# Transformer layer: gated delta rule, attention, memory cross-attention and MLP

A Trainium2 kernel in Tile, and a series of changes to it. Each change is traced through the code, then its result is given.

The kernel computes one layer for 256 tokens of width 2048: a gated delta-rule mixer and an eight-head attention side by side, a cross-attention to memory, and a squared-ReLU MLP. `Stream` walks `plan` in order, loads each weight block on the sync queue and splits it into a high and a low part, and `a_tile`, `a_group` and `b_group` take these units with `ws.next()` and accumulate three matmuls per k-tile in PSUM. Smaller work is written as generators in `bg`; each turn of a weight loop ends with `tick()`, which advances each generator to its next `yield`, so the code order interleaves them with the large matmuls. TensorE keeps this code order under `manual_schedule`, while dependencies recorded on tiles order the engines and queues. Buffers are tags with a fixed number of slots, such as `mm` and `ax` in PSUM and `vo`, `t1` and `t3` in SBUF, and a slot passes on when the last access to its tile is done.

## The inputs

The reference program's inputs, by name, type and shape:

~~~text
x: float32 [1, 256, 2048]
mem: float32 [1, 256, 2048]
pre_mix_norm: float32 [1, 2048]
w_in: float32 [1, 2048, 7184]
conv_w: float32 [1, 4, 3072]
a_log: float32 [1, 8]
dt_bias: float32 [1, 8]
gdn_norm_w: float32 [1, 128]
w_out: float32 [1, 2048, 2048]
post_mix_norm: float32 [1, 2048]
pre_mem_norm: float32 [1, 2048]
mem_kv_norm: float32 [1, 2048]
w_mq: float32 [1, 2048, 512]
w_mk: float32 [1, 2048, 512]
w_mv: float32 [1, 2048, 512]
w_mo: float32 [1, 512, 2048]
post_mem_norm: float32 [1, 2048]
pre_mlp_norm: float32 [1, 2048]
w_up: float32 [1, 2048, 8192]
w_down: float32 [1, 8192, 2048]
post_mlp_norm: float32 [1, 2048]
~~~

## The kernel

This version passes the check below.

~~~python
from contextlib import ExitStack
import concourse.bass as bass
import concourse.tile as tile
from concourse import mybir
from concourse._compat import with_exitstack
F32 = mybir.dt.float32
F32R = mybir.dt.float32r
I32 = mybir.dt.int32
AF = mybir.ActivationFunctionType
OP = mybir.AluOpType
AX = mybir.AxisListType
PSUM = bass.MemoryType.PSUM
DRAM = bass.MemoryType.DRAM
P = 128
T = 256
D = 2048
KT = 16
H = 8
HM = 4
EPS = 1e-6
QS = 128.0 ** -0.5
NEG = -1e30
RSQ = float(0x5F3759DF)
GH = 4 * (32 * T + 32)
NRAW, NHI, NLO, AHEAD = 3, 4, 4, 3
@with_exitstack
def layer(ctx, tc, xT, xn, memT, memn, cols, wab, win, wout, wmq, wmk, wmv, wmo, wup, wdn, wpost, out):
    nc = tc.nc
    V, S, G, TE = nc.vector, nc.scalar, nc.gpsimd, nc.tensor
    cp = ctx.enter_context(tc.tile_pool(name="cp", bufs=1))
    wp = ctx.enter_context(tc.tile_pool(name="wp", bufs=1))
    ap_ = ctx.enter_context(tc.tile_pool(name="act", bufs=1))
    sm = ctx.enter_context(tc.tile_pool(name="sm", bufs=1))
    ps = ctx.enter_context(tc.tile_pool(name="ps", bufs=1, space=PSUM))
    dr = ctx.enter_context(tc.tile_pool(name="dr", bufs=1, space=DRAM))
    def mm(o, l, r, start=True, stop=True, skip=False):
        TE.matmul(o, l, r, start=start, stop=stop, skip_group_check=skip)
    class Stream:
        def __init__(s, plan):
            s.units, s.done, s.pos, s.raw = [], [], 0, {}
            for n, (src, a, fine) in enumerate(plan):
                step = 1 if fine else a // 2
                s.units += [(n, src, a, k, step, fine) for k in range(0, a, step)]
        def emit(s):
            n, src, a, k, step, fine = s.units[len(s.done)]
            v = src.rearrange("p (a c) -> p a c", a=a)
            c = v.shape[2]
            if k == 0:
                s.raw[n] = wp.tile([P, a, c], F32, tag="wraw", name="wraw", bufs=NRAW)
                if not fine:
                    nc.sync.dma_start(s.raw[n], v)
            r = s.raw[n][:, k:k + step]
            if fine:
                nc.sync.dma_start(r, v[:, k:k + step])
            hi = wp.tile([P, step, c], F32R, tag="whi", name="whi", bufs=NHI)
            S.activation(hi, r, AF.Copy)
            lo = wp.tile([P, step, c], F32R, tag="wlo", name="wlo", bufs=NLO)
            V.tensor_tensor(lo, r, hi.bitcast(F32), OP.subtract)
            s.done.append([(hi[:, i], lo[:, i]) for i in range(step)])
        def next(s):
            while len(s.done) < min(s.pos + 1 + AHEAD, len(s.units)):
                s.emit()
            s.pos += 1
            u = s.done[s.pos - 1]
            s.done[s.pos - 1] = None
            return u
    bg = []
    def tick():
        for g in list(bg):
            if next(g, bg) is bg:
                bg.remove(g)
    def drain():
        while bg:
            tick()
    def mmps():
        return ps.tile([P, 512], F32, tag="mm", name="mm", bufs=4)
    def aux():
        return ps.tile([P, 512], F32, tag="ax", name="ax", bufs=3)
    def three(o, whi, wlo, act, k, first, last):
        mm(o, whi, act[0][k], start=first, stop=False)
        mm(o, whi, act[1][k], start=False, stop=False)
        mm(o, wlo, act[0][k], start=False, stop=last)
    def a_tile(act):
        o = mmps()[:, :T]
        k = 0
        while k < KT:
            for w in ws.next():
                three(o, *w, act, k, k == 0, k == KT - 1)
                k += 1
            tick()
        return o
    def a_group(act, order, pre=None):
        o = [mmps()[:, :T] for _ in range(4)]
        n = 0
        while n < KT:
            if pre:
                pre(n)
            for w in ws.next():
                for c in range(4):
                    cs = slice(c * P, (c + 1) * P)
                    three(o[c], w[0][:, cs], w[1][:, cs], act, order[n], n == 0, n == KT - 1)
                n += 1
            tick()
        return o
    def b_group(act, kts, last=False):
        o = [mmps() for _ in range(2)]
        def run(t, units, k):
            s = slice(t * P, (t + 1) * P)
            for w in units:
                kt = kts[k]
                f, l = k == 0, k == len(kts) - 1
                mm(o[t], act[0][kt][:, s], w[0], start=f, stop=False)
                mm(o[t], act[0][kt][:, s], w[1], start=False, stop=False)
                mm(o[t], act[1][kt][:, s], w[0], start=False, stop=l)
                k += 1
        k = 0
        while k < len(kts):
            w = ws.next()
            if last and k + 2 * len(w) == len(kts):
                w = w + ws.next()
            for t in range(2):
                run(t, w, k)
            k += len(w)
            tick()
        return o
    def rsqrt(y, a, tmp, half):
        V.tensor_scalar(y.bitcast(I32), a.bitcast(I32), -0.5, RSQ, OP.mult, OP.add)
        V.tensor_scalar(half, a, -0.5, None, OP.mult)
        for _ in range(3):
            V.tensor_tensor(tmp, y, y, OP.mult)
            V.tensor_tensor(tmp, tmp, half, OP.mult)
            V.scalar_tensor_tensor(y, tmp, 1.5, y, OP.add, OP.mult)
    def small(w, name):
        return sm.tile([P, w], F32, name=name, tag=name)
    def rstd_cols(ssq, name):
        r, a = small(2, name), small(2, "rsa")
        V.tensor_scalar(a, ssq, 1.0 / D, EPS, OP.mult, OP.add)
        rsqrt(r, a, small(2, "rst"), small(2, "rsh"))
        return r
    def row_bcast(r, name):
        dg = sm.tile([P, 2, P], F32, tag="diag", name="dg")
        pb = aux()
        for t in range(2):
            V.tensor_scalar(dg[:, t], ident, r[:, t:t + 1], None, OP.mult)
        for t in range(2):
            mm(pb[:, t * P:(t + 1) * P], ones, dg[:, t])
        b = sm.tile([P, T], F32, tag=name, name=name)
        S.activation(b, pb[:, :T], AF.Copy)
        return b
    def col_sum(sq, name):
        pc = aux()
        for t in range(2):
            mm(pc[:, t:t + 1], sq[:, t * P:(t + 1) * P], ones[:, 0:1])
        return rstd_cols(pc[:, 0:2], name)
    ctx.enter_context(tc.manual_schedule(engines={mybir.EngineType.PE}))
    ident = cp.tile([P, P], F32, name="ident")
    dist = cp.tile([P, 384], F32, name="dist")
    cmask = cp.tile([P, T], F32, name="cmask")
    ones = cp.tile([P, P], F32, name="ones")
    lm = cp.tile([P, 2, P], F32, name="lm")
    cl = cp.tile([P, 6 * KT + 96 + 3], F32, name="cl")
    S.dma_start(cl, cols)
    n_pre, n_post, n_pmem, n_kv, n_pomem, n_pmlp = [cl[:, i * KT:(i + 1) * KT] for i in range(6)]
    cw = cl[:, 96:192]
    gw = cl[:, 192:193]
    alog, dtb = cl[0:H, 193:194], cl[0:H, 194:195]
    def norm_split(act, xs, wcol, k):
        S.activation(act[0][k], xs, AF.Copy, scale=wcol[:, k:k + 1])
        V.scalar_tensor_tensor(act[1][k], xs, wcol[:, k:k + 1], act[0][k].bitcast(F32), OP.mult, OP.subtract)
    def xslot(name):
        hl = [ap_.tile([P, KT, T], F32R, tag="x" + i, name=name + i) for i in "hl"]
        return [[a[:, k] for k in range(KT)] for a in hl]
    plan = [(win[i], 4, i == 0) for i in range(4)]
    plan += [(win[i], KT, False) for i in range(4, 24)]
    plan += [(win[i], 4, False) for i in range(24, 32)]
    plan += [(win[i], KT, False) for i in range(32, 56)]
    plan += [(wout[i], 4, False) for i in range(16)]
    plan += [(wmk[i], KT, False) for i in range(HM)]
    plan += [(wmq[i], KT, False) for i in range(HM)]
    plan += [(wmv[i], 4, False) for i in range(4)]
    plan += [(wmo[i], 4, False) for i in range(4)]
    for half in range(2):
        plan += [(wup[32 * half + i], 4 if half == 0 and i < 4 else KT, False) for i in range(32)]
        plan += [(wdn[32 * half + i], 4, False) for i in range(32)]
    ws = Stream(plan)
    def prep(act, src, wcol, pool, q):
        xs = pool.tile([P, 4, T], F32, tag="xs", name="xs", bufs=2)
        nc.sync.dma_start(xs, src[q])
        for k in range(4):
            norm_split(act, xs[:, k], wcol, 4 * q + k)
    def stat_load(src, pool, name):
        ssq = small(2, name + "s")
        for t in range(2):
            xr = pool.tile([P, D], F32, tag="xr", name="xr", bufs=1)
            nc.sync.dma_start(xr, src[t])
            S.activation(xr, xr, AF.Square, accum_out=ssq[:, t:t + 1])
        return ssq
    hx = xslot("x0")
    with tc.tile_pool(name="ld", bufs=1) as ld:
        ii = ld.tile([P, 384], I32, name="ii")
        fi = ld.tile([P, 384], F32, name="fi")
        G.iota(ii[:, 0:128], pattern=[[1, 128]], base=0, channel_multiplier=-1)
        G.iota(ii[:, 128:384], pattern=[[1, 256]], base=-128, channel_multiplier=-1)
        xs0 = ld.tile([P, 4, T], F32, tag="xs", name="xs0", bufs=2)
        for k in range(4):
            S.dma_start(xs0[:, k], xT[0, :, k])
        def first(n):
            if n == 0:
                for k in range(4):
                    norm_split(hx, xs0[:, k], n_pre, k)
            if n % 4 == 0 and n < 12:
                prep(hx, xT, n_pre, ld, n // 4 + 1)
            if n == 12:
                V.tensor_copy(fi, ii)
                V.tensor_scalar(ident, fi[:, 0:128], 0.0, None, OP.is_equal)
                V.memset(ones, 1.0)
        o_first = a_group(hx, list(range(KT)), first)
        r0 = rstd_cols(stat_load(xn, ld, "x0"), "x0r")
        r0b = row_bcast(r0, "x0b")
        V.tensor_scalar(dist, fi, 0.0, NEG, OP.is_gt, OP.mult)
        V.scalar_tensor_tensor(dist, fi, 0.0, dist, OP.min, OP.add)
        V.memset(cmask[:, P:], 0.0)
        V.tensor_scalar(cmask[:, :P], fi[:, 0:128], 0.0, NEG, OP.is_lt, OP.mult)
        V.memset(lm, 0.0)
        V.memset(lm[32:64, 0, 0:32], 1.0)
        V.memset(lm[96:128, 0, 64:96], 1.0)
        V.memset(lm[64:128, 1, 0:64], 1.0)
    with tc.tile_pool(name="p1", bufs=1) as p1:
        def t1(shape=None, name="t1"):
            return p1.tile(shape or [P, T], F32, tag="t1", name=name, bufs=14)
        def t3(shape, name="t3"):
            return p1.tile(shape, F32, tag="t3", name=name, bufs=7)
        xcs = [p1.tile([P, 3 + T], F32, name=f"xc{i}", tag=f"xc{i}") for i in range(3)]
        for c in xcs:
            V.memset(c[:, 0:3], 0.0)
        count = [0]
        def conv_silu2(o, ch, dst):
            c = xcs[count[0] % 3]
            count[0] += 1
            V.tensor_tensor(c[:, 3:], o, r0b, OP.mult)
            y, th = t1(), t1()
            S.activation(y, c[:, 3:3 + T], AF.Copy, scale=cw[:, 4 * ch + 3:4 * ch + 4])
            for i in (2, 1, 0):
                V.scalar_tensor_tensor(y, c[:, i:i + T], cw[:, 4 * ch + i:4 * ch + i + 1], y, OP.mult, OP.add)
            S.activation(th, y, AF.Tanh, scale=0.5)
            V.scalar_tensor_tensor(dst, th, 1.0, y, OP.add, OP.mult)
        gscr = dr.tile([1, (H + 1) * GH], F32, name="gscr")
        GA = [p1.tile([P, 2, 384], F32, name=f"ga{h}", tag=f"ga{h}") for h in range(H)]
        ssk, ssqq, sso = small(16, "ssk"), small(16, "ssqq"), small(16, "sso")
        gcc, bec = small(16, "gcc"), small(16, "bec")
        rk, brk, bvk, cc = [small(16, n) for n in ("rk", "brk", "bvk", "cc")]
        gwh = small(1, "gwh")
        gd = dr.tile([1, H * T], F32, name="gd")
        rd = dr.tile([16, P], F32, name="rd")
        ab = p1.tile([40, T], F32, name="ab")
        kqs, vo = {}, {}
        def square_sums(x, dst, h):
            sq = t1()
            S.activation(sq, x, AF.Square)
            yield
            pc = aux()
            for b in range(2):
                mm(pc[:, b:b + 1], sq[:, b * P:(b + 1) * P], ones[:, 0:1])
            V.tensor_copy(dst[:, h::H], pc[:, 0:2])
        def ab_tile():
            raw = wp.tile([P, KT, 40], F32, tag="wraw", name="abraw", bufs=NRAW)
            nc.sync.dma_start(raw, wab.rearrange("p (k c) -> p k c", k=KT))
            hi = wp.tile([P, KT, 40], F32R, tag="whi", name="abh", bufs=NHI)
            S.activation(hi, raw, AF.Copy)
            lo = wp.tile([P, KT, 40], F32R, tag="wlo", name="abl", bufs=NLO)
            V.tensor_tensor(lo, raw, hi.bitcast(F32), OP.subtract)
            o = aux()[0:40, :T]
            for k in range(KT):
                three(o, hi[:, k], lo[:, k], hx, k, k == 0, k == KT - 1)
            return o
        def decays(o):
            V.memset(ab, 0.0)
            z, bb, e = t1([H, T]), t1([40, T]), t1([H, T])
            V.tensor_tensor(z, o[0:H], r0b[0:H], OP.mult)
            V.tensor_scalar(z, z, dtb, None, OP.add)
            V.tensor_tensor(bb[32:40], o[32:40], r0b[32:40], OP.mult)
            S.activation(bb[32:40], bb[32:40], AF.Tanh, scale=0.5)
            V.tensor_scalar(ab[32:40], bb[32:40], 0.5, 0.5, OP.mult, OP.add)
            V.tensor_scalar(e, z, -1.0, None, OP.mult)
            V.tensor_tensor(e, e, z, OP.min)
            ea = small(1, "ea")[0:H]
            S.activation(ea, alog, AF.Exp)
            S.activation(e, e, AF.Exp)
            S.activation(e, e, AF.Ln, bias=1.0)
            V.scalar_tensor_tensor(z, z, 0.0, e, OP.max, OP.add)
            V.tensor_scalar(z, z, ea, -1.0, OP.mult, OP.mult)
            for b in range(2):
                s = slice(b * P, (b + 1) * P)
                V.tensor_tensor_scan(ab[0:H, s], ones[0:H, 0:P], z[:, s], 0.0, OP.mult, OP.add)
            last = small(1, "gl")[0:H]
            V.tensor_copy(last, ab[0:H, P - 1:P])
            V.tensor_scalar(ab[0:H, 0:P], ab[0:H, 0:P], last, None, OP.subtract)
            G.dma_start(gd.rearrange("o (h t) -> (o h) t", h=H), ab[0:H])
            V.tensor_scalar(gwh, gw, 0.5, None, OP.mult)
            yield
            yield
            yield
            pt = aux()
            for b in range(2):
                TE.transpose(pt[:, b * 40:(b + 1) * 40], ab[:, b * P:(b + 1) * P], ident[0:40, 0:40])
            ptv = pt[:, 0:80].rearrange("p (b c) -> p b c", b=2)
            V.tensor_copy(gcc.rearrange("p (b h) -> p b h", b=2), ptv[:, :, 0:H])
            V.tensor_copy(bec.rearrange("p (b h) -> p b h", b=2), ptv[:, :, 32:40])
        def gram(h):
            kq = kqs[h]
            qs = square_sums(kq[:, 1], ssqq, h)
            next(qs)
            gr = t1()
            G.dma_start(gr, bass.AP(tensor=gd.tensor, offset=gd.offset + h * T, ap=[[0, P], [1, T]]))
            yield
            e = t3([P, 384])
            V.scalar_tensor_tensor(e[:, 0:T], gr, gcc[:, h:h + 1], cmask, OP.subtract, OP.min)
            V.scalar_tensor_tensor(e[:, T:], gr[:, P:], gcc[:, H + h:H + h + 1], cmask[:, 0:P], OP.subtract, OP.min)
            S.activation(e, e, AF.Exp)
            yield
            next(qs, None)
            g0, g1 = aux(), aux()
            mm(g0, kq[:, 0, 0:P], kq.rearrange("p a t -> p (a t)"))
            mm(g1[:, 0:T].rearrange("p (a t) -> p a t", a=2), kq[:, 0, P:T], kq[:, :, P:T])
            ga = GA[h]
            V.tensor_tensor(ga[:, :, 0:T], g0.rearrange("p (a t) -> p a t", a=2),
                            e[:, None, 0:T].to_broadcast([P, 2, T]), OP.mult)
            V.tensor_tensor(ga[:, :, T:], g1[:, 0:T].rearrange("p (a t) -> p a t", a=2),
                            e[:, None, T:].to_broadcast([P, 2, P]), OP.mult)
            for b in range(2):
                jk = t1([P, P])
                V.scalar_tensor_tensor(jk, ga[:, 0, 256 * b:256 * b + P], 1.0, ident, OP.mult, OP.mult,
                                       accum_out=ssk[:, b * H + h:b * H + h + 1])
            for b in range(2):
                G.dma_start(bass.AP(tensor=gscr.tensor, offset=gscr.offset + h * GH + b * P, ap=[[T, P], [1, P]]),
                            ga[:, 0, 256 * b:256 * b + P])
        tr = ap_.tile([P, 2, 16, P], F32, tag="yg", name="tr")
        G.memset(tr, 0.0)
        ntb = ap_.tile([64, 2, 32, 32], F32, tag="ym", name="ntb")
        pbm = p1.tile([P, 2, 1024], F32, tag="mv", name="pbk")
        def inverse():
            ssa = small(16, "ssa")
            V.tensor_scalar(ssa, ssk, 4 * EPS, None, OP.add)
            rsqrt(rk, ssa, small(16, "sst"), small(16, "ssh"))
            V.tensor_tensor(brk, bec, rk, OP.mult)
            V.scalar_tensor_tensor(cc, brk, -1.0, rk, OP.mult, OP.mult)
            V.tensor_scalar(bvk, brk, 0.5, None, OP.mult)
            yield
            ptc = aux()
            TE.transpose(ptc[0:16, 0:P], cc, ident)
            ccr = t1([16, P])
            V.tensor_copy(ccr, ptc[0:16, 0:P])
            ccd = dr.tile([16, P], F32, name="ccd")
            G.dma_start(ccd, ccr)
            nbk, tbk = ntb[:, 0], ntb[:, 1]
            pbk = pbm[0:64].rearrange("p a b -> p (a b)")[:, 0:1024].rearrange("p (a b) -> p a b", a=32)
            cbk = small(32, "cbk")[0:64]
            G.dma_start(cbk, bass.AP(tensor=ccd.tensor, offset=ccd.offset, ap=[[32, 64], [1, 32]]))
            for b in range(2):
                G.dma_start(nbk[32 * b:32 * b + 32],
                            bass.AP(tensor=gscr.tensor, offset=gscr.offset + b * P,
                                    ap=[[32 * T + 32, 32], [T, 32], [1, 32]]))
            V.memset(tbk, 0.0)
            V.memset(tbk.rearrange("p a b -> p (a b)")[:, 0::33], 1.0)
            yield
            yield
            V.tensor_tensor(nbk, nbk, cbk[:, None, :].to_broadcast([64, 32, 32]), OP.mult)
            for i in range(31):
                n, w = 31 - i, i + 1
                pr = pbk[:, 0:n, 0:w]
                V.tensor_tensor(pr, nbk[:, i, i + 1:32].unsqueeze(2).to_broadcast([64, n, w]),
                                tbk[:, i:i + 1, 0:w].to_broadcast([64, n, w]), OP.mult)
                V.tensor_tensor(tbk[:, i + 1:32, 0:w], tbk[:, i + 1:32, 0:w], pr, OP.add)
                if i % 3 == 2:
                    yield
            V.tensor_copy(pbk, tbk.rearrange("p a b -> p b a"))
            for x, src in enumerate((tbk, pbk)):
                sc = dr.tile([64, 1024], F32, name=f"sc{x}")
                G.dma_start(sc, src.rearrange("p a b -> p (a b)"))
                for g in range(4):
                    G.dma_start(tr[32 * g:32 * g + 32, x, :, 32 * g:32 * g + 32],
                                bass.AP(tensor=sc.tensor, offset=sc.offset + 1024 * g,
                                        ap=[[32, 32], [4096, 16], [1, 32]]))
            for _ in range(6):
                yield
            bg.extend(level(j) for j in range(0, 16, 4))
            for _ in range(5):
                yield
            for h in range(H):
                bg.append(delta_out(h))
                yield
                yield
                yield
        def level(j0):
            four = lambda p: p.rearrange("p (a b) -> p a b", a=4)
            for _ in range(j0 // 4):
                yield
            for l in range(2):
                py = aux()
                y = t3([P, 4, P])
                for j in range(4):
                    b, h = divmod(j0 + j, H)
                    mm(py[:, j * P:(j + 1) * P], GA[h][:, 0, 256 * b:256 * b + P], tr[:, 0, j0 + j])
                for j in range(4):
                    V.scalar_tensor_tensor(y[:, j], py[:, j * P:(j + 1) * P], cc[:, j0 + j:j0 + j + 1], lm[:, l],
                                           OP.mult, OP.mult)
                yield
                pr = aux()
                for j in range(4):
                    mm(pr[:, j * P:(j + 1) * P], y[:, j], tr[:, 1, j0 + j])
                if l == 0:
                    pt = aux()
                    for j in range(4):
                        mm(pt[:, j * P:(j + 1) * P], tr[:, 1, j0 + j], y[:, j])
                    V.tensor_tensor(tr[:, 0, j0:j0 + 4], tr[:, 0, j0:j0 + 4], four(pt), OP.add)
                V.tensor_tensor(tr[:, 1, j0:j0 + 4], tr[:, 1, j0:j0 + 4], four(pr), OP.add)
                yield
        def delta_out(h):
            vT = vo[h]
            pv = aux()
            vp = [t1([P, P]), t1([P, P])]
            for b in range(2):
                TE.transpose(pv[:, b * P:(b + 1) * P], vT[:, b * P:(b + 1) * P], ident)
            for b in range(2):
                S.activation(vp[b], pv[:, b * P:(b + 1) * P], AF.Copy, scale=bvk[:, b * H + h:b * H + h + 1])
            yield
            u = [t1([P, P]), t1([P, P])]
            pu = aux()
            mm(pu[:, 0:P], tr[:, 1, h], vp[0])
            S.activation(u[0], pu[:, 0:P], AF.Copy)
            yield
            px = aux()
            mm(px[:, 0:P], GA[h][:, 0, P:T], u[0])
            V.scalar_tensor_tensor(vp[1], px[:, 0:P], cc[:, H + h:H + h + 1], vp[1], OP.mult, OP.add)
            yield
            pu = aux()
            mm(pu[:, 0:P], tr[:, 1, H + h], vp[1])
            S.activation(u[1], pu[:, 0:P], AF.Copy)
            yield
            po = aux()
            mm(po[:, 0:P], u[0], GA[h][:, 1, 0:P])
            mm(po[:, P:T], u[0], GA[h][:, 1, P:T], stop=False)
            mm(po[:, P:T], u[1], GA[h][:, 1, T:], start=False)
            qs = square_sums(po[:, 0:T], sso, h)
            next(qs)
            ow = p1.tile([P, T], F32, tag="vo", name="ow", bufs=H)
            S.activation(ow, po[:, 0:T], AF.Copy, scale=gwh)
            vo[h] = ow
            yield
            next(qs, None)
            if h == H - 1:
                bg.append(gate_rows())
        def gate_rows():
            a, r = small(16, "ssa"), small(16, "ror")
            V.tensor_scalar(ssqq, ssqq, 4 * EPS, P * EPS, OP.add, OP.mult)
            V.scalar_tensor_tensor(a, sso, 1.0 / P, ssqq, OP.mult, OP.add)
            rsqrt(r, a, small(16, "sst"), small(16, "ssh"))
            yield
            ptc = aux()
            TE.transpose(ptc[0:16, 0:P], r, ident)
            rr = t1([16, P])
            V.tensor_copy(rr, ptc[0:16, 0:P])
            G.dma_start(rd, rr)
            for h in range(H):
                g = t1()
                G.dma_start(g.rearrange("p (b t) -> p b t", b=2),
                            bass.AP(tensor=rd.tensor, offset=rd.offset + h * P, ap=[[0, P], [H * P, 2], [1, P]]))
                V.tensor_tensor(vo[h], vo[h], g, OP.mult)
                if h % 2:
                    yield
        for j in range(2):
            kqs[j] = t3([P, 2, T])
            conv_silu2(o_first[2 * j], 8 + j, kqs[j][:, 0])
            conv_silu2(o_first[2 * j + 1], j, kqs[j][:, 1])
        bg.append(decays(ab_tile()))
        for h in range(2, H):
            kqs[h] = t3([P, 2, T])
            conv_silu2(a_tile(hx), 8 + h, kqs[h][:, 0])
            conv_silu2(a_tile(hx), h, kqs[h][:, 1])
            if h == 2:
                bg.append(gram(0))
                tick()
                bg.append(gram(1))
            bg.append(gram(h))
        for h in range(H):
            o = a_tile(hx)
            vo[h] = p1.tile([P, T], F32, tag="vo", name="vT", bufs=H)
            conv_silu2(o, 16 + h, vo[h])
            if h == 1:
                bg.append(inverse())
        mv = p1.tile([P, 2, 1024], F32, tag="mv", name="mv")
        for c in range(2):
            o = b_group(hx, list(range(KT)))
            for t in range(2):
                S.activation(mv[:, t, 512 * c:512 * (c + 1)], o[t], AF.Copy, scale=r0[:, t:t + 1])
        ym = ap_.tile([P, 2, H, T], F32R, tag="ym", name="ym")
        def moba(h, q, k):
            pS = aux()
            mm(pS[:, 0:P], q[:, 0:P], k[:, 0:P])
            mm(pS[:, P:384], q[:, P:T], k)
            s = t3([P, 384])
            V.scalar_tensor_tensor(s, dist, 2.0 ** -(h + 1), pS[:, 0:384], OP.mult, OP.add)
            mx, su, rs = [sm.tile([P, 2], F32, tag=i, name=i, bufs=2) for i in ("mx", "su", "rs")]
            blk = (slice(0, P), slice(P, 384))
            for t in range(2):
                V.tensor_reduce(mx[:, t:t + 1], s[:, blk[t]], AX.X, OP.max, negate=True)
            for t in range(2):
                S.activation(s[:, blk[t]], s[:, blk[t]], AF.Exp, bias=mx[:, t:t + 1], accum_out=su[:, t:t + 1])
            V.reciprocal(rs, su)
            for t in range(2):
                V.tensor_scalar(s[:, blk[t]], s[:, blk[t]], rs[:, t:t + 1], None, OP.mult)
            yield
            yield
            pP = aux()
            for c in (0, P, T):
                TE.transpose(pP[:, c:c + P], s[:, c:c + P], ident)
            pt = t3([P, 384])
            S.activation(pt, pP[:, 0:384], AF.Copy)
            yield
            po = aux()
            hs = slice(h * P, (h + 1) * P)
            mm(po[:, 0:P], mv[:, 0, hs], pt[:, 0:P])
            mm(po[:, P:T], mv[:, 0, hs], pt[:, P:T], stop=False)
            mm(po[:, P:T], mv[:, 1, hs], pt[:, T:384], start=False)
            S.activation(ym[:, 0, h], po[:, 0:T], AF.Copy)
            V.tensor_tensor(ym[:, 1, h], po[:, 0:T], ym[:, 0, h].bitcast(F32), OP.subtract)
        for h in range(H):
            o = a_tile(hx)
            q, k = t1(), t1()
            V.scalar_tensor_tensor(q, o, QS, r0b, OP.mult, OP.mult)
            o = a_tile(hx)
            V.tensor_tensor(k, o, r0b, OP.mult)
            bg.append(moba(h, q, k))
        yg = None
        zs = []
        def gated(h, z):
            V.tensor_tensor(z, vo[h], z, OP.mult)
            S.activation(yg[:, 0, h], z, AF.Copy)
            V.tensor_tensor(yg[:, 1, h], z, yg[:, 0, h].bitcast(F32), OP.subtract)
        for h in range(H):
            o = a_tile(hx)
            z, th = t1(), t1()
            V.tensor_tensor(z, o, r0b, OP.mult)
            S.activation(th, z, AF.Tanh, scale=0.5)
            V.scalar_tensor_tensor(z, th, 1.0, z, OP.add, OP.mult)
            if yg is None and not bg:
                yg = ap_.tile([P, 2, H, T], F32R, tag="yg", name="yg")
            zs.append((h, z))
            if yg is not None:
                for a in zs:
                    gated(*a)
                zs = []
        assert not bg and not zs
    xp = ctx.enter_context(tc.tile_pool(name="xp", bufs=1))
    x1 = xp.tile([P, KT, T], F32, tag="x1", name="x1")
    with ExitStack() as es:
        p2 = es.enter_context(tc.tile_pool(name="p2", bufs=1))
        for q in range(4):
            nc.sync.dma_start(x1[:, 4 * q:4 * q + 4], xT[q])
        ssr = small(8, "ssr")
        def stat_out(o, c, dst, copy):
            for t in range(2):
                jk = p2.tile([P, 512], F32, tag="jk", name="jk")
                S.activation(jk, o[t], AF.Square, accum_out=ssr[:, 4 * t + c:4 * t + c + 1])
                if c < 3:
                    copy(dst[:, t, 512 * c:512 * (c + 1)], o[t])
        def residual(src, last, wcol, ncol, act, name):
            ssq = small(2, "ssq")
            V.tensor_reduce(ssq, ssr.rearrange("p (t c) -> p t c", t=2), AX.X, OP.add)
            r = rstd_cols(ssq, name)
            acc = p2.tile([P, 2, T], F32, tag="acc", name="acc")
            for n, c in enumerate((3, 0, 1, 2)):
                m = [p2.tile([P, 512], F32, tag="mr", name="mr", bufs=5) for _ in range(2)]
                for t in range(2):
                    S.activation(m[t], last[t] if c == 3 else src[:, t, 512 * c:512 * (c + 1)], AF.Copy,
                                 scale=r[:, t:t + 1])
                for i in range(2):
                    yield
                    pT = aux()
                    for j in range(2):
                        for t in range(2):
                            TE.transpose(pT[:, j * T + t * P:j * T + (t + 1) * P],
                                         m[t][:, (2 * i + j) * P:(2 * i + j + 1) * P], ident)
                    for j in range(2):
                        k = 4 * c + 2 * i + j
                        V.scalar_tensor_tensor(x1[:, k], pT[:, j * T:(j + 1) * T], wcol[:, k:k + 1], x1[:, k],
                                               OP.mult, OP.add)
                        norm_split(act, x1[:, k], ncol, k)
                    k = 4 * c + 2 * i
                    if n + i == 0:
                        S.activation(acc, x1[:, k:k + 2], AF.Square)
                    else:
                        sq = p2.tile([P, 2, T], F32, tag="mr", name="sq", bufs=5)
                        S.activation(sq, x1[:, k:k + 2], AF.Square)
                        V.tensor_tensor(acc, acc, sq, OP.add)
            V.tensor_tensor(acc[:, 0], acc[:, 0], acc[:, 1], OP.add)
            yield
            yield
            rows.append(col_sum(acc[:, 0], name + "n"))
            yield
            rows[-1] = row_bcast(rows[-1], name + "nb")
        rows = []
        y = [[yg[:, i, k] for k in range(H)] + [ym[:, i, k] for k in range(H)] for i in range(2)]
        order = list(range(8, 16)) + list(range(8))
        mix = p2.tile([P, 2, D], F32, tag="mix", name="mix")
        hm = xslot("m0")
        ssm = []
        with tc.tile_pool(name="ld2", bufs=1) as ld2:
            def mem_in():
                for q in range(4):
                    prep(hm, memT, n_kv, ld2, q)
                    for _ in range(4):
                        yield
                ssm.append(rstd_cols(stat_load(memn, ld2, "mm"), "mmr"))
                yield
                yield
                ssm.append(row_bcast(ssm[0], "mmb"))
            bg.append(mem_in())
            for c in range(4):
                om = b_group(y, order)
                stat_out(om, c, mix, lambda d, s: S.activation(d, s, AF.Copy))
            assert not bg
        rm, rmb = ssm
        p2c = es.enter_context(tc.tile_pool(name="p2c", bufs=1))
        km = p2c.tile([P, HM, T], F32, name="km")
        yb = [ap_.tile([P, 2, H, T], F32R, tag=t, name="h1" + t) for t in ("yg", "ym")]
        h1 = [[a[:, i, k] for i in range(2) for k in range(H)] for a in yb]
        bg.append(residual(mix, om, n_post, n_pmem, h1, "x1"))
        next(bg[0])
        for h in range(HM):
            V.tensor_tensor(km[:, h], a_tile(hm), rmb, OP.mult)
        qm = p2c.tile([P, HM, T], F32, name="qm")
        vm = p2c.tile([P, 2, 512], F32, name="vm")
        chl = p2c.tile([P, 2, HM, T], F32R, name="chl")
        pts = {}
        def cross(h):
            pS = aux()
            for t in range(2):
                mm(pS[:, t * T:(t + 1) * T], qm[:, h, t * P:(t + 1) * P], km[:, h])
            s = p2.tile([P, 2, T], F32, tag="mr", name="cs", bufs=5)
            mx, su, rs = [sm.tile([P, 2], F32, tag=i, name=i, bufs=2) for i in ("mx", "su", "rs")]
            V.tensor_reduce(mx, pS.rearrange("p (a b) -> p a b", a=2), AX.X, OP.max, negate=True)
            for t in range(2):
                S.activation(s[:, t], pS[:, t * T:(t + 1) * T], AF.Exp, bias=mx[:, t:t + 1], accum_out=su[:, t:t + 1])
            V.reciprocal(rs, su)
            for t in range(2):
                V.tensor_scalar(s[:, t], s[:, t], rs[:, t:t + 1], None, OP.mult)
            yield
            yield
            pP = aux()
            for m in range(2):
                for t in range(2):
                    TE.transpose(pP[:, m * T + t * P:m * T + (t + 1) * P], s[:, t, m * P:(m + 1) * P], ident)
            pts[h] = p2c.tile([P, 2, T], F32, tag="cpt", name="cpt", bufs=HM)
            S.activation(pts[h], pP.rearrange("p (a b) -> p a b", a=2), AF.Copy)
        om = [a_tile(h1) for _ in range(2)]
        assert not bg
        for h in range(HM):
            if h > 1:
                om.append(a_tile(h1))
            V.scalar_tensor_tensor(qm[:, h], om[h], QS, rows[0], OP.mult, OP.mult)
            if h:
                bg.append(cross(h - 1))
        bg.append(cross(HM - 1))
        o = b_group(hm, list(range(KT)))
        for t in range(2):
            S.activation(vm[:, t], o[t], AF.Copy, scale=rm[:, t:t + 1])
        assert not bg
        for h in range(HM):
            po = aux()
            for m in range(2):
                mm(po[:, 0:T], vm[:, m, h * P:(h + 1) * P], pts[h][:, m], start=m == 0, stop=m == 1)
            S.activation(chl[:, 0, h], po[:, 0:T], AF.Copy)
            V.tensor_tensor(chl[:, 1, h], po[:, 0:T], chl[:, 0, h].bitcast(F32), OP.subtract)
        ch = [[chl[:, i, k] for k in range(HM)] for i in range(2)]
        ca = p2.tile([P, 2, D], F32, tag="mix", name="ca")
        for c in range(4):
            om = b_group(ch, list(range(HM)))
            stat_out(om, c, ca, V.tensor_copy)
        h2 = xslot("h2")
        res = residual(ca, om, n_pomem, n_pmlp, h2, "x2")
        next(res)
        next(res)
        x2n = None
        def step(n):
            if n % 2 == 0:
                next(res, None)
        o_first = a_group(h2, list(range(12, 16)) + list(range(12)), step)
        for _ in res:
            pass
    p3 = ctx.enter_context(tc.tile_pool(name="p3", bufs=1))
    x2n = p3.tile([P, 2, D], F32, name="x2n")
    ssf = small(8, "ssf")
    r2b = rows[1]
    def natural():
        for t in range(2):
            for c in range(4):
                px = aux()
                for i in range(4):
                    TE.transpose(px[:, i * P:(i + 1) * P], x1[:, 4 * c + i, t * P:(t + 1) * P], ident)
                S.activation(x2n[:, t, 512 * c:512 * (c + 1)], px, AF.Copy)
                yield
    for half in range(2):
        pc = [ap_.tile([P, 2, 8, T], F32R, tag=t, name="f" + t) for t in ("yg", "ym")]
        pc += [p3.tile([P, 2, 8, T], F32R, tag="fp", name="fp", bufs=2) for _ in range(2)]
        f = [[pc[k // 8][:, i, k % 8] for k in range(32)] for i in range(2)]
        def up_out(o, j):
            t = p3.tile([P, T], F32, tag="ft", name="ft", bufs=3)
            V.tensor_tensor(t, o, r2b, OP.mult)
            V.scalar_tensor_tensor(t, t, 0.0, t, OP.max, OP.mult)
            S.activation(f[0][j], t, AF.Copy)
            V.tensor_tensor(f[1][j], t, f[0][j].bitcast(F32), OP.subtract)
        j = 0
        if half == 0:
            for o in o_first:
                up_out(o, j)
                j += 1
            bg.append(natural())
        while j < 32:
            up_out(a_tile(h2), j)
            j += 1
        if half == 0:
            fd = xp.tile([P, 2, D], F32, tag="x1", name="fd")
        else:
            wrow = ap_.tile([P, D], F32, tag="xl", name="wrow")
            nc.sync.dma_start(wrow, bass.AP(tensor=wpost.tensor, offset=wpost.offset, ap=[[0, P], [1, D]]))
        for c in range(4):
            o = b_group(f, list(range(32)), last=half == 1 and c == 3)
            cs = slice(512 * c, 512 * (c + 1))
            for t in range(2):
                if half == 0:
                    S.activation(fd[:, t, cs], o[t], AF.Copy)
                else:
                    V.tensor_tensor(fd[:, t, cs], fd[:, t, cs], o[t], OP.add)
                    jk = p3.tile([P, 512], F32, tag="fj", name="fj")
                    S.activation(jk, fd[:, t, cs], AF.Square, accum_out=ssf[:, 4 * t + c:4 * t + c + 1])
                    V.tensor_tensor(fd[:, t, cs], fd[:, t, cs], wrow[:, cs], OP.mult)
    for t in range(2):
        ssq, a, r = small(1, f"fs{t}"), small(1, f"fa{t}"), small(1, f"fr{t}")
        V.tensor_reduce(ssq, ssf[:, 4 * t:4 * t + 4], AX.X, OP.add)
        V.tensor_scalar(a, ssq, 1.0 / D, EPS, OP.mult, OP.add)
        rsqrt(r, a, small(1, f"ft{t}"), small(1, f"fh{t}"))
        for c in range(4):
            cs = slice(512 * c, 512 * (c + 1))
            V.scalar_tensor_tensor(x2n[:, t, cs], fd[:, t, cs], r, x2n[:, t, cs], OP.mult, OP.add)
            nc.sync.dma_start(out[t, :, cs], x2n[:, t, cs])
def prepare(inputs):
    import numpy as np
    g = {k: np.ascontiguousarray(v) for k, v in inputs.items()}
    c = np.ascontiguousarray
    def a_cols(w):
        n = w.shape[1] // P
        return w.reshape(KT, P, n, P).transpose(2, 1, 0, 3).reshape(n, P, D)
    def b_cols(w):
        kq, cg = w.shape[0] // 512, w.shape[1] // 512
        return w.reshape(kq, 4, P, cg, 512).transpose(3, 0, 2, 1, 4).reshape(cg, kq, P, D)
    def seq(x):
        return c(x.reshape(T, 4, 4, P).transpose(1, 3, 2, 0)), c(x.reshape(2, P, D))
    def col(v):
        return v.reshape(-1, P).T
    wi = g["w_in"][0]
    gq, gk, gv, gz = [a_cols(wi[:, i * 1024:(i + 1) * 1024]) for i in range(4)]
    o = 4112
    mq, mk = [a_cols(wi[:, o + i * 1024:o + (i + 1) * 1024]) for i in range(2)]
    mv = b_cols(wi[:, o + 2048:])
    first = b_cols(np.concatenate([wi[:, 1024 * (1 - i) + h * P:1024 * (1 - i) + (h + 1) * P]
                                   for h in range(2) for i in range(2)], axis=1))
    pairs = np.stack([gk[2:], gq[2:]], 1).reshape(12, P, D)
    mqk = np.stack([mq, mk], 1).reshape(16, P, D)
    win = np.concatenate([first.reshape(4, P, D), pairs, gv, mv.reshape(8, P, D), mqk, gz])
    z24 = np.zeros((D, 24), wi.dtype)
    wab = np.concatenate([wi[:, 4096:4104], z24, wi[:, 4104:4112]], axis=1)
    wab = wab.reshape(KT, P, 40).transpose(1, 0, 2).reshape(P, KT * 40)
    rows = np.zeros((P, 2), wi.dtype)
    rows[:H, 0] = g["a_log"][0]
    rows[:H, 1] = g["dt_bias"][0]
    cols = np.concatenate(
        [col(g[n][0]) for n in ("pre_mix_norm", "post_mix_norm", "pre_mem_norm", "mem_kv_norm", "post_mem_norm",
                                "pre_mlp_norm")]
        + [g["conv_w"][0].reshape(4, 24, P).transpose(2, 1, 0).reshape(P, 96), g["gdn_norm_w"][0][:, None], rows],
        axis=1)
    order = list(range(8, 16)) + list(range(8))
    wo = b_cols(g["w_out"][0].reshape(KT, P, D)[order].reshape(D, D)).reshape(16, P, D)
    up = g["w_up"][0]
    first = b_cols(up[:, :512]).reshape(4, P, D)[[3, 0, 1, 2]]
    wup = np.concatenate([first, a_cols(up)[4:]])
    wd = g["w_down"][0]
    wdn = np.concatenate([b_cols(wd[i * 4096:(i + 1) * 4096]).reshape(32, P, D) for i in range(2)])
    xT, xn = seq(g["x"][0])
    memT, memn = seq(g["mem"][0])
    arrays = dict(xT=xT, xn=xn, memT=memT, memn=memn, cols=cols, wab=wab, win=win, wout=wo,
                  wmq=a_cols(g["w_mq"][0]), wmk=a_cols(g["w_mk"][0]), wmv=b_cols(g["w_mv"][0])[0],
                  wmo=b_cols(g["w_mo"][0])[:, 0], wup=wup, wdn=wdn, wpost=g["post_mlp_norm"])
    return {k: c(v) for k, v in arrays.items()}
def kernel(**inputs):
    import numpy as np
    import concourse.bacc as bacc
    from concourse.bass_utils import run_bass_kernel_spmd
    nc = bacc.Bacc("TRN2", target_bir_lowering=False, num_devices=1)
    arrays, args = {}, []
    for name, a in prepare(inputs).items():
        arrays[f"in_{name}_dram"] = a
        args.append(nc.dram_tensor(f"in_{name}_dram", a.shape, mybir.dt.from_np(a.dtype), kind="ExternalInput").ap())
    args.append(nc.dram_tensor("out_0_dram", (2, P, D), F32, kind="ExternalOutput").ap())
    with tile.TileContext(nc) as tc:
        layer(tc, *args)
    r = run_bass_kernel_spmd(nc, [arrays], core_ids=[0])
    return np.asarray(r.results[0]["out_0_dram"]).reshape(1, T, D)
~~~

## The check

Each version is built for the chip and then run in the instruction-level simulator with its race detector on. The run must end, and the outputs must be finite and agree with the reference within bounds. A version can fail by a data race (a PSUM bank conflict among them), a semaphore race, a deadlock, NaN or inf, wrong values, a read of memory that it has not written, or a refusal by the build. The simulator fills memory that was never written with NaN and refuses most reads of bytes that still belong to an earlier tile. Tile gives a tile its slot at its first write; tiles of one tag take their slots in the order in which the code first writes them, while other ready work may be reordered; a deadlock over slots is found when the kernel is built.

## Change 1, to the kernel above

~~~diff
--- before.py
+++ after.py
@@ -202,14 +202,16 @@
         G.iota(ii[:, 0:128], pattern=[[1, 128]], base=0, channel_multiplier=-1)
         G.iota(ii[:, 128:384], pattern=[[1, 256]], base=-128, channel_multiplier=-1)
         xs0 = ld.tile([P, 4, T], F32, tag="xs", name="xs0", bufs=2)
+        nc.sync.dma_start(xs0[:, 0], xT[0, :, 0])
+        S.dma_start(xs0[:, 1:4], xT[0, :, 1:4])
         for k in range(4):
-            S.dma_start(xs0[:, k], xT[0, :, k])
+            norm_split(hx, xs0[:, k], n_pre, k)
+        ssq0 = []
         def first(n):
-            if n == 0:
-                for k in range(4):
-                    norm_split(hx, xs0[:, k], n_pre, k)
-            if n % 4 == 0 and n < 12:
-                prep(hx, xT, n_pre, ld, n // 4 + 1)
+            if n < 3:
+                prep(hx, xT, n_pre, ld, n + 1)
+            if n == 4:
+                ssq0.append(stat_load(xn, ld, "x0"))
             if n == 12:
                 V.tensor_copy(fi, ii)
                 V.tensor_scalar(ident, fi[:, 0:128], 0.0, None, OP.is_equal)
~~~

The first x chunk is loaded over two queues and split before `a_group`, the remaining `prep` calls move to n = 0, 1 and 2, and a `stat_load` is added at n = 4. Two things are to be checked: whether the two `xs` slots rotate so that each `hx` chunk is ready for its matmuls, and whether both `stat_load` calls can share the single `x0s` and `xr` slots.

`plan` marks entry 0 as fine, so its four units carry one k-tile each and later units two; `pre(n)` is called at n = 0, 1, 2, 3, 4, 6, 8, 10, 12, 14. The two loads into `xs0` cover k = 0 and k = 1 to 3, and their splits write `hx` chunks 0 to 3 ahead of `a_group`. `prep` at n = 0, 1, 2 writes chunks 4–7, 8–11 and 12–15, before the matmuls at n = 4, 8 and 12. Of the two `xs` slots, `xs0` and q = 1 take one each; q = 2 follows the splits of `xs0`, and q = 3 those of q = 1. These splits need only loads, so the slots rotate.

`stat_load` is called at n = 4 and again on the `r0` line. Each of the four `xr` tiles is loaded, squared in place and never touched again, so one slot serves them in turn. The first `x0s` tile has only its two `accum_out` writes, since `ssq0` is not read; it is then released. The second gets both columns before `rstd_cols` reads it.

Verdict: it passes the check.

Result: the version passed the check.

## Change 2, to the kernel above

~~~diff
--- before.py
+++ after.py
@@ -493,6 +493,10 @@
             o = b_group(hx, list(range(KT)))
             for t in range(2):
                 S.activation(mv[:, t, 512 * c:512 * (c + 1)], o[t], AF.Copy, scale=r0[:, t:t + 1])
+        for h in range(H):
+            o = a_tile(hx)
+            vo[h] = p1.tile([P, T], F32, tag="vo", name="vT", bufs=H)
+            conv_silu2(o, 16 + h, vo[h])
         ym = ap_.tile([P, 2, H, T], F32R, tag="ym", name="ym")
         def moba(h, q, k):
             pS = aux()
@@ -611,7 +615,7 @@
                     prep(hm, memT, n_kv, ld2, q)
                     for _ in range(4):
                         yield
-                ssm.append(rstd_cols(stat_load(memn, ld2, "mm"), "mmr"))
+                ssm.append(rstd_cols(stat_load(memn, ld2, "mm", 1), "mmr"))
                 yield
                 yield
                 ssm.append(row_bcast(ssm[0], "mmb"))
~~~

A second loop of eight `a_tile` and `conv_silu2` calls into `vo` is added after the `mv` groups, and the memory-side `stat_load` call gains a fourth argument. Two things are to be checked: whether every `ws.next()` receives the `plan` unit its consumer expects, in shape and count, and whether the `stat_load` definition accepts the arguments of each call.

`plan` holds 24 entries of the 16-k-tile shape, `win[32]` to `win[55]`, behind the `mv` blocks, and then `wout` with four k-tiles of 512 columns. Each `a_tile` takes one 16-k-tile entry as two units. The earlier value loop still stands and has taken `win[16]` to `win[23]`. The added loop therefore takes `win[32]` to `win[39]`, which `prepare` filled with attention query and key weights; their 128-column shape fits, so nothing objects. The `moba` loop takes the next 16, `win[40]` to `win[55]`.

The gate loop then calls `o = a_tile(hx)` at h = 0 and receives `wout[0]`, whose `whi` is 512 columns wide. The Trainium skill's page "TensorE: Matmul & The Clock Gate" gives a matmul as `lhsT.T @ rhs`, so 512 output rows are asked of an `o` with 128 partitions. The first `mm` in `three` is refused.

A second fault waits: `stat_load(src, pool, name)` takes three arguments and `mem_in` passes four. `mem_in` is created after the gate loop, so the matmul is met first.

Verdict: the build refuses it.

Result: the version was refused by the build.

~~~text
AssertionError: matmul output partition dimension mismatch: expected 512 (lhsT free dimension), but got 128
  line 545, in layer: o = a_tile(hx)
  line 88, in a_tile: three(o, *w, act, k, k == 0, k == KT - 1)
  line 80, in three: mm(o, whi, act[0][k], start=first, stop=False)
  line 37, in mm: TE.matmul(o, l, r, start=start, stop=stop, skip_group_check=skip)
~~~

## Change 3, on top of change 1

~~~diff
--- before.py
+++ after.py
@@ -93,9 +93,10 @@
         o = [mmps()[:, :T] for _ in range(4)]
         n = 0
         while n < KT:
+            u = ws.next()
             if pre:
                 pre(n)
-            for w in ws.next():
+            for w in u:
                 for c in range(4):
                     cs = slice(c * P, (c + 1) * P)
                     three(o[c], w[0][:, cs], w[1][:, cs], act, order[n], n == 0, n == KT - 1)
@@ -171,9 +172,9 @@
         hl = [ap_.tile([P, KT, T], F32R, tag="x" + i, name=name + i) for i in "hl"]
         return [[a[:, k] for k in range(KT)] for a in hl]
     plan = [(win[i], 4, i == 0) for i in range(4)]
-    plan += [(win[i], KT, False) for i in range(4, 24)]
+    plan += [(win[i], KT, False) for i in range(4, 16)]
     plan += [(win[i], 4, False) for i in range(24, 32)]
-    plan += [(win[i], KT, False) for i in range(32, 56)]
+    plan += [(win[i], KT, False) for i in list(range(16, 24)) + list(range(32, 56))]
     plan += [(wout[i], 4, False) for i in range(16)]
     plan += [(wmk[i], KT, False) for i in range(HM)]
     plan += [(wmq[i], KT, False) for i in range(HM)]
@@ -188,10 +189,10 @@
         nc.sync.dma_start(xs, src[q])
         for k in range(4):
             norm_split(act, xs[:, k], wcol, 4 * q + k)
-    def stat_load(src, pool, name):
+    def stat_load(src, pool, name, bufs=2):
         ssq = small(2, name + "s")
         for t in range(2):
-            xr = pool.tile([P, D], F32, tag="xr", name="xr", bufs=1)
+            xr = pool.tile([P, D], F32, tag="xr", name="xr", bufs=bufs)
             nc.sync.dma_start(xr, src[t])
             S.activation(xr, xr, AF.Square, accum_out=ssq[:, t:t + 1])
         return ssq
@@ -217,7 +218,7 @@
                 V.tensor_scalar(ident, fi[:, 0:128], 0.0, None, OP.is_equal)
                 V.memset(ones, 1.0)
         o_first = a_group(hx, list(range(KT)), first)
-        r0 = rstd_cols(stat_load(xn, ld, "x0"), "x0r")
+        r0 = rstd_cols(ssq0[0], "x0r")
         r0b = row_bcast(r0, "x0b")
         V.tensor_scalar(dist, fi, 0.0, NEG, OP.is_gt, OP.mult)
         V.scalar_tensor_tensor(dist, fi, 0.0, dist, OP.min, OP.add)
@@ -338,9 +339,10 @@
                             ga[:, 0, 256 * b:256 * b + P])
         tr = ap_.tile([P, 2, 16, P], F32, tag="yg", name="tr")
         G.memset(tr, 0.0)
-        ntb = ap_.tile([64, 2, 32, 32], F32, tag="ym", name="ntb")
-        pbm = p1.tile([P, 2, 1024], F32, tag="mv", name="pbk")
+        ntb = ap_.tile([64, 3, 32, 32], F32, tag="ym", name="ntb")
         def inverse():
+            while len(bg) > 1:
+                yield
             ssa = small(16, "ssa")
             V.tensor_scalar(ssa, ssk, 4 * EPS, None, OP.add)
             rsqrt(rk, ssa, small(16, "sst"), small(16, "ssh"))
@@ -354,8 +356,7 @@
             V.tensor_copy(ccr, ptc[0:16, 0:P])
             ccd = dr.tile([16, P], F32, name="ccd")
             G.dma_start(ccd, ccr)
-            nbk, tbk = ntb[:, 0], ntb[:, 1]
-            pbk = pbm[0:64].rearrange("p a b -> p (a b)")[:, 0:1024].rearrange("p (a b) -> p a b", a=32)
+            nbk, tbk, pbk = ntb[:, 0], ntb[:, 1], ntb[:, 2]
             cbk = small(32, "cbk")[0:64]
             G.dma_start(cbk, bass.AP(tensor=ccd.tensor, offset=ccd.offset, ap=[[32, 64], [1, 32]]))
             for b in range(2):
@@ -373,7 +374,7 @@
                 V.tensor_tensor(pr, nbk[:, i, i + 1:32].unsqueeze(2).to_broadcast([64, n, w]),
                                 tbk[:, i:i + 1, 0:w].to_broadcast([64, n, w]), OP.mult)
                 V.tensor_tensor(tbk[:, i + 1:32, 0:w], tbk[:, i + 1:32, 0:w], pr, OP.add)
-                if i % 3 == 2:
+                if i % 2 == 1:
                     yield
             V.tensor_copy(pbk, tbk.rearrange("p a b -> p b a"))
             for x, src in enumerate((tbk, pbk)):
@@ -383,10 +384,10 @@
                     G.dma_start(tr[32 * g:32 * g + 32, x, :, 32 * g:32 * g + 32],
                                 bass.AP(tensor=sc.tensor, offset=sc.offset + 1024 * g,
                                         ap=[[32, 32], [4096, 16], [1, 32]]))
-            for _ in range(6):
+            for _ in range(8):
                 yield
             bg.extend(level(j) for j in range(0, 16, 4))
-            for _ in range(5):
+            for _ in range(8):
                 yield
             for h in range(H):
                 bg.append(delta_out(h))
@@ -484,17 +485,16 @@
                 tick()
                 bg.append(gram(1))
             bg.append(gram(h))
+        bg.append(inverse())
+        mv = p1.tile([P, 2, 1024], F32, tag="mv", name="mv")
+        for c in range(2):
+            o = b_group(hx, list(range(KT)))
+            for t in range(2):
+                S.activation(mv[:, t, 512 * c:512 * (c + 1)], o[t], AF.Copy, scale=r0[:, t:t + 1])
         for h in range(H):
             o = a_tile(hx)
             vo[h] = p1.tile([P, T], F32, tag="vo", name="vT", bufs=H)
             conv_silu2(o, 16 + h, vo[h])
-            if h == 1:
-                bg.append(inverse())
-        mv = p1.tile([P, 2, 1024], F32, tag="mv", name="mv")
-        for c in range(2):
-            o = b_group(hx, list(range(KT)))
-            for t in range(2):
-                S.activation(mv[:, t, 512 * c:512 * (c + 1)], o[t], AF.Copy, scale=r0[:, t:t + 1])
         ym = ap_.tile([P, 2, H, T], F32R, tag="ym", name="ym")
         def moba(h, q, k):
             pS = aux()
@@ -613,7 +613,7 @@
                     prep(hm, memT, n_kv, ld2, q)
                     for _ in range(4):
                         yield
-                ssm.append(rstd_cols(stat_load(memn, ld2, "mm"), "mmr"))
+                ssm.append(rstd_cols(stat_load(memn, ld2, "mm", 1), "mmr"))
                 yield
                 yield
                 ssm.append(row_bcast(ssm[0], "mmb"))
~~~

The `mv` groups move ahead of the value tiles in `plan` and code, `inverse` is queued earlier behind a wait on `bg`, `pbk` moves into `ntb`, and the early `ssq0` feeds `r0`. Two things are to be checked: whether `inverse` starts only after every `gram` has written `ssk`, and whether each `delta_out` finds its `vo[h]` written with `bg` empty by the closing assertion.

`gram` needs three ticks and each `a_tile` gives two, so the four ticks at h = 7 finish `gram(6)`, and `inverse` is appended with only `gram(7)` ahead of it. The two `mv` groups then tick 16 times. At ticks 1 and 2 `len(bg) > 1` holds and `inverse` yields. At tick 3 `gram(7)` writes `ssk` columns 7 and 15, ends and is removed; `inverse`, next in the list, sees length 1 and reads all 16 written columns.

`inverse` then yields three times up to tick 5, fifteen in the elimination up to 20, eight up to 28, queues `level` at 29 and appends `delta_out(h)` at tick 37 + 3h. The value tiles use ticks 17 to 32, so `vo[7]` is written after tick 32, before `delta_out(0)` starts at 38. The last `level` update falls at 36.

`delta_out(7)` ends at tick 64, `gate_rows` at 70 and `moba(7)` at 68. The gate loop covers ticks 65 to 80, so `yg` appears at h = 2 and the assertion finds both lists empty.

Verdict: it passes the check.

Result: the version passed the check.

## Change 4, on top of change 3

~~~diff
--- before.py
+++ after.py
@@ -73,7 +73,7 @@
         while bg:
             tick()
     def mmps():
-        return ps.tile([P, 512], F32, tag="mm", name="mm", bufs=4)
+        return ps.tile([P, 512], F32, tag="mm", name="mm", bufs=5)
     def aux():
         return ps.tile([P, 512], F32, tag="ax", name="ax", bufs=3)
     def three(o, whi, wlo, act, k, first, last):
@@ -341,8 +341,6 @@
         G.memset(tr, 0.0)
         ntb = ap_.tile([64, 3, 32, 32], F32, tag="ym", name="ntb")
         def inverse():
-            while len(bg) > 1:
-                yield
             ssa = small(16, "ssa")
             V.tensor_scalar(ssa, ssk, 4 * EPS, None, OP.add)
             rsqrt(rk, ssa, small(16, "sst"), small(16, "ssh"))
~~~

The `mm` tag goes from four PSUM buffers to five, and the loop at the head of `inverse` that yields while other generators remain in `bg` is removed. Two things are to be checked: whether the `mm` and `ax` buffers together fit in the PSUM banks, and whether every column of `ssk` is written by `gram` before `inverse` reads it.

`mmps` and `aux` each hand out `[P, 512]` F32 tiles, 2 KiB per partition, and `ps` has no other tag. Five `mm` and three `ax` buffers make 8 tiles, and the Trainium skill's page "PSUM — Partial Sum Buffer" gives 8 banks of 2 KiB. They fit exactly.

`ssk` is a `small(16, "ssk")` tile that no memset touches; `gram(h)` writes its columns h and 8 + h through `accum_out`, in the part behind its second `yield`. When `inverse` is appended, `gram(7)` was appended just before and has had no tick. At the first tick of the `mv` groups `gram(7)` runs to its first `yield`, and `inverse` goes straight to `V.tensor_scalar(ssa, ssk, 4 * EPS, None, OP.add)`, which reads all 16 columns. The writes of columns 7 and 15 come two ticks later in the code, so the read waits only for `gram(0)` to `gram(6)`.

It meets two columns not yet written. One tick later `inverse` would also load head 7 of `gscr` before `gram(7)` stores it, but the `ssk` read stands first.

Verdict: it reads memory that it has not written, or goes out of bounds.

Result: the version read memory that it had not written, or went out of bounds.

~~~text
RuntimeError: Attempt to read data for sbuf tensor ssk_455 (id: 72) accessed memory that's partially uninitialized
~~~

## Change 5, on top of change 3

~~~diff
--- before.py
+++ after.py
@@ -73,7 +73,7 @@
         while bg:
             tick()
     def mmps():
-        return ps.tile([P, 512], F32, tag="mm", name="mm", bufs=4)
+        return ps.tile([P, 512], F32, tag="mm", name="mm", bufs=5)
     def aux():
         return ps.tile([P, 512], F32, tag="ax", name="ax", bufs=3)
     def three(o, whi, wlo, act, k, first, last):
@@ -374,7 +374,7 @@
                 V.tensor_tensor(pr, nbk[:, i, i + 1:32].unsqueeze(2).to_broadcast([64, n, w]),
                                 tbk[:, i:i + 1, 0:w].to_broadcast([64, n, w]), OP.mult)
                 V.tensor_tensor(tbk[:, i + 1:32, 0:w], tbk[:, i + 1:32, 0:w], pr, OP.add)
-                if i % 2 == 1:
+                if i % 3 == 2:
                     yield
             V.tensor_copy(pbk, tbk.rearrange("p a b -> p b a"))
             for x, src in enumerate((tbk, pbk)):
@@ -384,10 +384,10 @@
                     G.dma_start(tr[32 * g:32 * g + 32, x, :, 32 * g:32 * g + 32],
                                 bass.AP(tensor=sc.tensor, offset=sc.offset + 1024 * g,
                                         ap=[[32, 32], [4096, 16], [1, 32]]))
-            for _ in range(8):
+            for _ in range(6):
                 yield
             bg.extend(level(j) for j in range(0, 16, 4))
-            for _ in range(8):
+            for _ in range(5):
                 yield
             for h in range(H):
                 bg.append(delta_out(h))
~~~

The `mm` tag goes from four buffers to five, and `inverse` yields less often in its elimination loop and before queueing `level` and `delta_out`. Two things are to be checked: whether each `delta_out(h)` runs after `vo[h]` is written, with the `vo` slots free in order, and whether every `level` update of `tr` precedes the `delta_out` reads of it.

`inverse` still holds until tick 3 of the `mv` groups, when `gram(7)` has ended. Three yields take it to tick 5, ten in the elimination to 15, six to 21; `level` is queued at 22 and `delta_out(h)` is appended at tick 27 + 3h, starting one tick later. `vo[h]` is written after tick 18 + 2h, always before 28 + 3h. In the eight-slot tag `vo`, `ow` of head 0 comes at tick 32, as the eighth tile behind `vT` 0 to 6. `vT` 7 follows and takes the slot of `vT` 0, last read by transposes at tick 28. Each later `ow` at tick 32 + 3h finds `vT` 0 to h already read.

`level(j0)` begins at tick 23 with j0 // 4 idle ticks and four of work, so the final updates fall at ticks 26, 27, 28 and 29. `delta_out(0)` reads `tr[:, 1, 0]` at 29, after `level(0)`, and `tr[:, 1, 8]` at 31, after `level(8)`; later heads read later.

Five `mm` and three `ax` tiles of 2 KiB fill the eight PSUM banks.

Verdict: it passes the check.

Result: the version passed the check.

## Change 6, to the kernel above

~~~diff
--- before.py
+++ after.py
@@ -171,9 +171,9 @@
         hl = [ap_.tile([P, KT, T], F32R, tag="x" + i, name=name + i) for i in "hl"]
         return [[a[:, k] for k in range(KT)] for a in hl]
     plan = [(win[i], 4, i == 0) for i in range(4)]
-    plan += [(win[i], KT, False) for i in range(4, 24)]
+    plan += [(win[i], KT, False) for i in range(4, 16)]
     plan += [(win[i], 4, False) for i in range(24, 32)]
-    plan += [(win[i], KT, False) for i in range(32, 56)]
+    plan += [(win[i], KT, False) for i in list(range(16, 24)) + list(range(32, 56))]
     plan += [(wout[i], 4, False) for i in range(16)]
     plan += [(wmk[i], KT, False) for i in range(HM)]
     plan += [(wmq[i], KT, False) for i in range(HM)]
@@ -188,10 +188,10 @@
         nc.sync.dma_start(xs, src[q])
         for k in range(4):
             norm_split(act, xs[:, k], wcol, 4 * q + k)
-    def stat_load(src, pool, name):
+    def stat_load(src, pool, name, bufs=2):
         ssq = small(2, name + "s")
         for t in range(2):
-            xr = pool.tile([P, D], F32, tag="xr", name="xr", bufs=1)
+            xr = pool.tile([P, D], F32, tag="xr", name="xr", bufs=bufs)
             nc.sync.dma_start(xr, src[t])
             S.activation(xr, xr, AF.Square, accum_out=ssq[:, t:t + 1])
         return ssq
~~~

The `plan` places win[24] to win[31] ahead of win[16] to win[23], and `stat_load` gains a `bufs` parameter that defaults to two `xr` buffers. Two things are to be checked: whether the units from `ws.next()` match in order and shape what `a_tile` and `b_group` consume, and whether two `xr` buffers fit in SBUF in both `ld` and `ld2`.

`Stream` hands out units strictly in `plan` order. The first `a_group` takes `win[0]` to `win[3]`, and the twelve `a_tile` calls for h = 2 to 7 take `win[4]` to `win[15]`. The code then still runs the value loop, `vo[h]` with `conv_silu2(o, 16 + h, vo[h])`, ahead of the `mv` groups. Its first `a_tile` at h = 0 now receives `win[24]`, an entry with a = 4, so each k-tile is 2048 / 4 = 512 columns wide where `a_tile` needs 128. In `three` the first `mm` uses `whi` as the stationary operand, whose 512 columns become output rows, while `o` has 128 partitions. The build refuses that matmul.

One `xr` tile is 2048 × 4 bytes, 8 KiB per partition. In the fuller phase, `ld2` holds 24 KiB beside `wp` 56, `act` 64, `xp` 16, `p2` 30, `cp` under 6 and `sm` under 8, below 204 KiB. The Trainium skill's page "SBUF — State Buffer" gives 208 KiB usable, so this place holds.

Verdict: the build refuses it.

Result: the version was refused by the build.

~~~text
AssertionError: matmul output partition dimension mismatch: expected 512 (lhsT free dimension), but got 128
  line 486, in layer: o = a_tile(hx)
  line 88, in a_tile: three(o, *w, act, k, k == 0, k == KT - 1)
  line 80, in three: mm(o, whi, act[0][k], start=first, stop=False)
  line 37, in mm: TE.matmul(o, l, r, start=start, stop=stop, skip_group_check=skip)
~~~

## Change 7, on top of change 3

~~~diff
--- before.py
+++ after.py
@@ -73,7 +73,7 @@
         while bg:
             tick()
     def mmps():
-        return ps.tile([P, 512], F32, tag="mm", name="mm", bufs=4)
+        return ps.tile([P, 512], F32, tag="mm", name="mm", bufs=5)
     def aux():
         return ps.tile([P, 512], F32, tag="ax", name="ax", bufs=3)
     def three(o, whi, wlo, act, k, first, last):
@@ -172,9 +172,9 @@
         hl = [ap_.tile([P, KT, T], F32R, tag="x" + i, name=name + i) for i in "hl"]
         return [[a[:, k] for k in range(KT)] for a in hl]
     plan = [(win[i], 4, i == 0) for i in range(4)]
-    plan += [(win[i], KT, False) for i in range(4, 16)]
+    plan += [(win[i], KT, False) for i in range(4, 24)]
     plan += [(win[i], 4, False) for i in range(24, 32)]
-    plan += [(win[i], KT, False) for i in list(range(16, 24)) + list(range(32, 56))]
+    plan += [(win[i], KT, False) for i in range(32, 56)]
     plan += [(wout[i], 4, False) for i in range(16)]
     plan += [(wmk[i], KT, False) for i in range(HM)]
     plan += [(wmq[i], KT, False) for i in range(HM)]
@@ -189,10 +189,10 @@
         nc.sync.dma_start(xs, src[q])
         for k in range(4):
             norm_split(act, xs[:, k], wcol, 4 * q + k)
-    def stat_load(src, pool, name, bufs=2):
+    def stat_load(src, pool, name):
         ssq = small(2, name + "s")
         for t in range(2):
-            xr = pool.tile([P, D], F32, tag="xr", name="xr", bufs=bufs)
+            xr = pool.tile([P, D], F32, tag="xr", name="xr", bufs=1)
             nc.sync.dma_start(xr, src[t])
             S.activation(xr, xr, AF.Square, accum_out=ssq[:, t:t + 1])
         return ssq
~~~

The `mm` tag goes to five buffers, `plan` returns to win[4] to win[23] ahead of win[24] to win[31], and `stat_load` loses its `bufs` parameter for one `xr` buffer. Two things are to be checked: whether `stat_load` accepts the arguments of every call to it, and whether the `plan` order matches the order in which `b_group` and `a_tile` consume units.

`def stat_load(src, pool, name)` now takes three parameters. The call at n = 4, `stat_load(xn, ld, "x0")`, passes three, and its two `xr` tiles share the single slot in turn. The call in `mem_in`, `stat_load(memn, ld2, "mm", 1)`, still passes four and would raise when that generator reaches it, in the `ld2` block behind the whole mixer.

An earlier line breaks before it. `plan` now gives `win[4]` to `win[23]` with a = 16 and then `win[24]` to `win[31]` with a = 4. The code is that of the version it starts from: twelve `a_tile` calls take `win[4]` to `win[15]`, and the next consumer is the first `mv` call, `o = b_group(hx, list(range(KT)))`. Its first `ws.next()` returns half of `win[16]`, eight k-tiles of 2048 / 16 = 128 columns.

In `run` at t = 0 the weight `w[0]` is the moving operand, so the matmul yields 128 output columns, while `o[0]` is a full `[P, 512]` tile. The widths differ, and the build stops at that first `mm`.

Verdict: the build refuses it.

Result: the version was refused by the build.

~~~text
AssertionError: matmul output free dimension mismatch: expected 128 (rhs free dimension), but got 512
  line 491, in layer: o = b_group(hx, list(range(KT)))
  line 123, in b_group: run(t, w, k)
  line 113, in run: mm(o[t], act[0][kt][:, s], w[0], start=f, stop=False)
  line 37, in mm: TE.matmul(o, l, r, start=start, stop=stop, skip_group_check=skip)
~~~
